# A change to a kernel

A Trainium2 kernel in raw Bass. Each change is traced through the code before it is run; then its result is given, and at the end why.

## The inputs

From the reference program:

~~~python
D_MODEL = 1024
BATCH = 1
SEQ = 256
DEPTH = 1
N_BRANCH = 4
BRANCH_WIDTH = 512
RWKV_HEADS = 8
RWKV_HEAD_DIM = BRANCH_WIDTH // RWKV_HEADS
RWKV_DECAY_RANK = 64
RWKV_ICL_RANK = 64
RWKV_VALUE_RANK = 32
RWKV_GATE_RANK = 128
RWKV_LNX_EPS = 64e-5
HGRN_HEADS = 4
HGRN_HEAD_DIM = BRANCH_WIDTH // HGRN_HEADS
MLSTM_HEADS = 4
MLSTM_HEAD_DIM = BRANCH_WIDTH // MLSTM_HEADS
CHUNK = 64
LRU_BLOCKS = 8
LRU_BLOCK_DIM = BRANCH_WIDTH // LRU_BLOCKS
LRU_C = 8.0
CONV_WIDTH = 4
N_EXPERTS = 32
TOP_K = 4
D_EXPERT = 1024
SWIGLU_LIMIT = 7.0
SWIGLU_ALPHA = 1.702
EXPERT_BLOCK = 128
D_PLE = 256
LN_EPS = 1e-5
NORM_EPS = 1e-6
DEEPNORM_ALPHA = (2 * DEPTH) ** 0.25
DEEPNORM_BETA = (8 * DEPTH) ** -0.25
RWKV_SPLITS = (BRANCH_WIDTH, BRANCH_WIDTH, BRANCH_WIDTH, RWKV_DECAY_RANK, RWKV_ICL_RANK, RWKV_GATE_RANK)
RWKV_COLS = 3 * BRANCH_WIDTH + RWKV_DECAY_RANK + RWKV_ICL_RANK + RWKV_GATE_RANK
HGRN_COLS = 4 * BRANCH_WIDTH
MLSTM_COLS = 4 * BRANCH_WIDTH + 2 * MLSTM_HEADS
def setup_inputs(seed=0):
    out = dict(first_inputs(seed))
    for name, value in second_inputs(seed + 1).items():
        if name != "x":
            out[name + "_2"] = value
    return out
def setup_inputs(seed=0):
    import zlib
    import numpy as np
    out = dict(_drawn_inputs(seed))
    spreads = {}
    factors = {'rwkv_w2': 2.7,
     'rwkv_lnx_b': 3.67,
     'mlstm_conv_b': 3.399,
     'mlstm_i_bias': 200.0,
     'lru_bx': 7.214,
     'lru_ba': 8.0,
     'expert_b_gu': 4.614,
     'expert_b_down': 3.439,
     'ev_a_q_norm_2': 8.0,
     'ev_a_k_norm_2': 8.0,
     'od_c_q_norm_2': 8.0,
     'od_c_k_norm_2': 8.0,
     'od_c_sinks_2': 8.0,
     'od_d_scale_2': 3.005}
    for name, (base, spread) in spreads.items():
        noise = np.random.default_rng([zlib.crc32(name.encode()), seed]).standard_normal(out[name].shape)
        drawn = base * np.exp(spread * noise) if base else spread * noise
        out[name] = jnp.asarray(drawn.astype(out[name].dtype))
    for name, factor in factors.items():
        out[name] = (out[name] * factor).astype(out[name].dtype)
    return out
~~~

## The kernel

This version passes the check below. Parts that the changes do not touch are left out, as marked.

~~~python
from contextlib import ExitStack
import numpy as np
import concourse.bass as bass
from concourse import mybir
F32 = mybir.dt.float32
ALU = mybir.AluOpType
ACT = mybir.ActivationFunctionType
AX = mybir.AxisListType
P = 128
T1 = 256
META = 16
T2 = T1 + META
# ... lines 13 to 22 left out
RC = 16
# ... lines 24 to 94 left out
def constants():
    i = np.arange(P)
    c = {}
    c["eye"] = np.eye(P)
# ... lines 99 to 113 left out
    t = np.arange(T1)
    every = np.ones((P, 1))
    c["restart_rwkv"] = every * (t % RC != 0)
    c["restart_row"] = every * (t != 0)
    pair, tm, col_pair, col_tm = i // RC % 4, i % RC, i[:64] // RC, i[:64] % RC
# ... lines 119 to 124 left out
    levels = [np.eye(P)]
# ... lines 126 to 147 left out
    return {k: np.ascontiguousarray(v, dtype=np.float32) for k, v in c.items()}
CONST_SETS = {"all": ["eye", "ones", "ones_pair"],
# ... lines 150 to 154 left out
              "ret": ["rot", "cos", "sin", "ret_q", "ret_k"], "ret_heads": ["ret_mask", "head_gather", "head_spread"],
              "odd": ["swa_mask", "pool_inv", "pair_gather", "pair_spread"]}
class Signal:
    def __init__(self, sem, count=0):
        self.sem, self.posts, self.takes, self.turn, self.turn_post = sem, count, count, None, None
# ... lines 160 to 162 left out
    def post(self):
        self.posts += 1
        return self.sem, 1
    def take(self, n=1):
        self.takes += n
        return self.sem, self._value(self.takes, self.turn)
    def posted(self):
        return self.sem, self._value(self.posts, self.turn_post)
# ... lines 171 to 173 left out
    def begin(self, i, per, posts=False):
        if posts:
            self.turn_post, self._p0 = (i, per), self.posts
        else:
            self.turn, self._t0 = (i, per), self.takes
    def end(self, times, posts=False):
        if posts:
            per, self.turn_post = self.turn_post[1], None
            assert self.posts - self._p0 == per, (self.sem, "posts", self.posts - self._p0, per)
            self.posts = self._p0 + per * times
# ... lines 184 to 187 left out
def counters(signals):
    return [(q.posts, q.takes) for q in signals]
def set_counters(signals, saved):
    for q, (posts, takes) in zip(signals, saved):
        q.posts, q.takes = posts, takes
class Weights:
    def __init__(self, ring, loaded, used):
        self.ring, self.loaded, self.used, self.at, self.pending, self.turn = ring, loaded, used, 0, None, None
    def take(self, pe, n=1):
        chunk, place = divmod(self.at, CHUNK_TILES)
        slot = chunk % SLOTS
        assert place + n <= CHUNK_TILES
        if place == 0:
            uses = chunk // SLOTS + 1
            if self.turn is not None:
                uses = self.turn[0] * self.turn[1] + uses
            pe.wait_ge(self.loaded[slot], uses * 16)
            assert self.pending is None
            if chunk:
                self.pending = (chunk - 1) % SLOTS
        self.at += n
        return self.ring[:, slot, place * P:(place + n) * P]
# ... lines 210 to 215 left out
def recycle(K):
    K.spare += [(s.sem, s.posts) for s in K.counts if s.takes in (s.start, s.posts)]
    K.counts = []
def matmul(K, out, lhsT, rhs, start, stop, signal=None):
    ins = K.nc.tensor.matmul(out, lhsT, rhs, start=start, stop=stop)
    if signal is not None:
        ins.then_inc(*signal.post())
    elif K.weights.pending is not None:
        ins.then_inc(K.weights.used[K.weights.pending], 1)
        K.weights.pending = None
    return ins
def stream_linear(K, pe, n_out, x, k_tiles, tokens, ready, free, banks=(0, 1, 2, 3), side=None, x_ready=None):
# ... lines 228 to 247 left out
def linker(eng, chain):
    def then(ins):
        ins.then_inc(*chain.post())
        eng.wait_ge(*chain.posted())
    return then
class Norm:
    def __init__(self, K, st, name, x, out, lhsT, count, eps, mean=True, whole=False, banks=(4, 5)):
        self.K, self.x, self.out, self.lhsT, self.count, self.eps, self.mean, self.whole = \
# ... lines 256 to 290 left out
    def dve(self, dve, chain, last):
        K, c = self.K, 1.0 / self.count
        if self.mean:
            dve.drain().then_inc(*self.given.post())
            if self.whole:
                dve.wait_ge(*self.summed.take())
                dve.tensor_scalar(self.rstd[:, :], K.bank[self.banks[0]][:, 0:self.t], c, None, ALU.mult).then_inc(*chain.post())
                dve.wait_ge(*chain.posted())
                mean = self.rstd[:, :].rearrange("p (a t) -> p a t", a=1).to_broadcast([P, self.n, self.t])
                dve.tensor_tensor(out=self.out, in0=self.x, in1=mean, op=ALU.subtract).then_inc(*chain.post())
            else:
                parts = self._parts()
                dve.wait_ge(*self.summed.take(len(parts)))
                for b, i, m in parts:
                    dve.scalar_tensor_tensor(out=flat(self.out[:, i:i + m, :]), in0=K.bank[b][:, 0:m * self.t], scalar=-c,
                                             in1=flat(self.x[:, i:i + m, :]), op0=ALU.mult, op1=ALU.add).then_inc(*chain.post())
            dve.wait_ge(*chain.posted())
# ... lines 308 to 313 left out
        for b, i, m in parts:
# ... lines 315 to 317 left out
            ins.then_inc(*(self.var if (b, i, m) == parts[-1] else chain).post())
        dve.wait_ge(*self.root.take())
        dve.reciprocal(self.rstd[:, :], self.rstd[:, :]).then_inc(*chain.post())
        dve.wait_ge(*chain.posted())
# ... lines 322 to 325 left out
class HeadNorm:
    def __init__(self, K, st, name, n, squares, gather, spread, count, sum_bank, banks):
        self.K, self.n, self.squares, self.gather_by, self.spread_by, self.count, self.sum_bank, self.banks = \
            K, n, squares, gather, spread, count, sum_bank, banks
        self.rows = st.enter_context(K.nc.sbuf_tensor(name + "_head_rms", [HEAD_ROWS, T2], F32))
        self.squared, self.gathered, self.var, self.root, self.inverse, self.ready, self.free, self.chain = \
# ... lines 332 to 359 left out
def end_stage(K):
# ... lines 361 to 370 left out
        act.wait_ge(K.stage_done, 3 * n)
    @K.block.vector
    def _(dve):
        dve.drain().then_inc(K.stage_done, 1)
        dve.wait_ge(K.stage_done, 3 * n)
# ... lines 376 to 386 stand in the diff
    def _(pool):
        for dst, src in pairs:
            pool.dma_start(dst, src).then_inc(K.small_loaded, 16)
    K.small_loads += len(pairs)
def log_sigmoid(K, st, name, x, out):
# ... lines 392 to 396 left out
    def act_log(act, chain):
        act.wait_ge(*abs_ready.take())
        act.activation(a[:, :], a[:, :], ACT.Exp, scale=-1.0).then_inc(*chain.post())
        act.wait_ge(*chain.posted())
# ... lines 401 to 406 left out
def rwkv_branch(K):
    nc, block, bank, col = K.nc, K.block, K.bank, K.col
    T = T1
    y = K.y_branch[:, 0]
    with ExitStack() as st:
        def sb(name, shape):
            return st.enter_context(nc.sbuf_tensor("rwkv_" + name, shape, F32))
        con = load_constants(K, st, "rwkv")
        w2a2, g2 = sb("w2a2", [P, W]), sb("g2", [P, W])
        load(K, [(w2a2[:, :], K.dram["rwkv_w2a2"]), (g2[:, :], K.dram["rwkv_g2"])])
        loads = 16 * K.small_loads
# ... lines 418 to 425 stand in the diff
        with ExitStack() as middle:
            tw, sg, av, lw, kk, nrm, en = (middle.enter_context(nc.sbuf_tensor("rwkv_" + n, shape, F32)) for n, shape in (
                ("tanh_w", [64, T]), ("sig_g", [P, T]), ("a", [P, 4, T]), ("log_w", [P, 4, T]), ("kk", [P, 4, T]),
                ("kk_norm", [P, 4, T]), ("exp_neg", [P, 4, T])))
        bonus = sq
# ... lines 431 to 487 left out
        def _(dve):
# ... lines 489 to 507 left out
                ins = dve.tensor_tensor_scan(out=lsum[:, q, :], data0=con["restart_rwkv"][:, :], data1=lw[:, q, :],
                                             initial=0.0, op0=ALU.mult, op1=ALU.add)
                then(ins)
            dve.tensor_tensor(out=lprev[:, :, :], in0=lsum[:, :, :], in1=lw[:, :, :], op=ALU.subtract).then_inc(*sums_ready.post())
            for q in range(4):
                then(dve.tensor_scalar(kk[:, q, :], k[:, q, :], col("rwkv_k_k", q), None, ALU.mult))
# ... lines 514 to 520 stand in the diff
            then(dve.reciprocal(nrm[:, :, :], nrm[:, :, :]))
            then(dve.tensor_tensor(out=nrm[:, :, :], in0=kk[:, :, :], in1=nrm[:, :, :], op=ALU.mult))
            dve.wait_ge(*exps_ready.take())
            then(dve.scalar_tensor_tensor(out=at[:, :, :], in0=nrm[:, :, :], scalar=-1.0, in1=lprev[:, :, :], op0=ALU.mult, op1=ALU.mult))
            then(dve.tensor_tensor(out=bt[:, :, :], in0=nrm[:, :, :], in1=av[:, :, :], op=ALU.mult))
            then(dve.tensor_tensor(out=bt[:, :, :], in0=bt[:, :, :], in1=en[:, :, :], op=ALU.mult))
            then(dve.tensor_tensor(out=rt[:, :, :], in0=r, in1=ew[:, :, :], op=ALU.mult))
            then(dve.tensor_tensor(out=kk[:, :, :], in0=r, in1=kt[:, :, :], op=ALU.mult))
# ... lines 529 to 534 left out
            then(dve.tensor_tensor(out=kt[:, :, :], in0=kt[:, :, :], in1=en[:, :, :], op=ALU.mult))
# ... lines 536 to 538 left out
        rwkv_chunks(K, st, con, ops, ew, y)
# ... lines 540 to 557 left out
def rwkv_chunks(K, st, con, ops, ew, y):
    nc, block, bank = K.nc, K.block, K.bank
    NCH, R = T1 // RC, 64
    def sb(name, shape):
        return st.enter_context(nc.sbuf_tensor("rwkv_" + name, shape, F32))
    cur = sb("chunk", [P, 5, R])
    xar = sb("ar_by_pair", [P, 2, 4 * (R + RC)])
    state = sb("state", [P, 4, 64])
    mt_b, mt_k, m_b = sb("mt_b", [P, 2, R]), sb("mt_k", [P, 2, R]), sb("m_b", [P, R])
# ... lines 567 to 569 left out
    x1, x2, x4, x8 = (sb(n, [P, R]) for n in ("x1", "x2", "x4", "x8"))
    rhs, u, y_rows = sb("rhs", [P, 64]), sb("u", [P, 64]), sb("y_rows", [P, 64])
    to_pe, to_dve, rows_ready, rows_sb, y_sb, y_turned, y_done, chain = (
        new_signal(K, "rwc_" + n) for n in ("for_tensor", "for_vector", "rows_ready", "rows_sb", "y_rows", "y_turned", "y_done", "chain"))
    rows_too = rows_sb.reader()
    halves = (slice(0, 64), slice(64, P))
    eye = K.con["eye"]
    def product(out, lhsT, rhs, start=True, stop=True):
# ... lines 578 to 610 stand in the diff
            product(lambda h: bank[1][h, 0:R], lambda h: m2[h, :], lambda h: x1[h, :])
            product(lambda h: bank[2][h, 0:R], lambda h: m2t[h, :], lambda h: m2[h, :])
            product(lambda h: bank[3][h, 0:R], lambda h: m2[h, :], lambda h: m2t[h, :]).then_inc(*to_dve.post())
            v = lambda h: rows_vbk[h, 0, :]
            product(lambda h: bank[6][h, 0:64], lambda h: mt_k[h, 0, :], v, False, True).then_inc(*to_dve.post())
            product(lambda h: bank[7][h, 0:64], lambda h: mt_k[h, 1, :], v, False, False)
            growth = lambda h: bank[5][h, 0:256]
            by = lambda x: lambda h: x[h, :, :].rearrange("p a v -> p (a v)")
            pe.wait_ge(*to_pe.take())
            gate()
            product(lambda h: bank[0][h, 0:R], lambda h: m4t[h, :], lambda h: m4[h, :])
            product(lambda h: bank[1][h, 0:R], lambda h: m4[h, :], lambda h: x2[h, :]).then_inc(*to_dve.post())
            product(growth, lambda h: rows_vbk[h, 2, :], by(v_by), True, False)
# ... lines 624 to 638 stand in the diff
    @block.scalar
    def _(act):
        with act.Fori(0, NCH) as i:
            rows_ready.begin(i, 1)
            y_turned.begin(i, 2)
            y_done.begin(i, 1, posts=True)
            act.wait_ge(*rows_ready.take())
            act.activation(rows_vbk[:, :, :].rearrange("p a v -> p (a v)"), bank[3][:, 0:192], ACT.Copy).then_inc(*rows_sb.post())
            act.wait_ge(*y_turned.take())
            act.activation(y_rows[:, :], bank[7][:, 0:64], ACT.Copy).then_inc(*y_sb.post())
            act.wait_ge(*y_turned.take())
            act.activation(y[:, :, bass.ds(i * RC, RC)], bank[4][:, 0:64].rearrange("p (a t) -> p a t", a=4), ACT.Copy)\
               .then_inc(*y_done.post())
            rows_ready.end(NCH)
            y_turned.end(NCH)
            y_done.end(NCH, posts=True)
    @block.vector
    def _(dve):
        then = linker(dve, chain)
        then(dve.memset(xar[:, :, :], 0.0))
        then(dve.memset(state[:, :, :], 0.0))
# ... lines 660 to 676 stand in the diff
            dve.wait_ge(*rows_too.take())
            dve.tensor_tensor(out=v_by[:, :, :], in0=by_pair(rows_vbk[:, 0, :]), in1=pair, op=ALU.mult)
            dve.tensor_tensor(out=x1[:, :], in0=mt_b[:, 0, :], in1=con["rwkv_one"][:, :], op=ALU.add)
            dve.wait_ge(*to_dve.take())
            dve.tensor_copy(m2[:, :], bank[0][:, 0:R])
            dve.tensor_copy(m2t[:, :], bank[1][:, 0:R]).then_inc(*to_pe.post())
            dve.wait_ge(*to_dve.take())
            dve.tensor_tensor(out=x2[:, :], in0=x1[:, :], in1=bank[1][:, 0:R], op=ALU.add)
            dve.tensor_copy(m4[:, :], bank[2][:, 0:R])
            dve.tensor_copy(m4t[:, :], bank[3][:, 0:R]).then_inc(*to_pe.post())
            dve.wait_ge(*to_dve.take())
            dve.tensor_copy(rhs[:, :], bank[6][:, 0:64])
# ... lines 689 to 703 stand in the diff
        dve.wait_ge(*y_done.posted())
def hgrn_branch(K):
    nc, block, bank, col = K.nc, K.block, K.bank, K.col
    T = T1
    y = K.y_branch[:, 1]
    with ExitStack() as st:
        def sb(name, shape):
            return st.enter_context(nc.sbuf_tensor("hgrn_" + name, shape, F32))
        con = load_constants(K, st, "hgrn")
# ... lines 713 to 721 left out
        v_ready, v_free, inputs = new_signal(K, "hg_v_ready"), new_signal(K, "hg_v_free"), new_signal(K, "hg_inputs")
# ... lines 723 to 729 left out
        def _(pe):
            stream_linear(K, pe, 12, lambda kt: K.x[:, kt, 0:T], DT, T, z_ready, z_free)
            stream_tokens(K, pe, lambda kt: K.x[:, kt, :], [(0, P), (P, P)], 4, v_ready, v_free, (4, 5))
            for level in range(9):
                pe.wait_ge(*level_ready.take())
                if level < 8:
                    for h in range(4):
                        for b in range(2):
                            at = h * T + b * P
                            ins = nc.tensor.matmul(bank[(2 * h + b) // 4 + 2 * (level % 2)][:, (2 * h + b) % 4 * P:(2 * h + b) % 4 * P + P],
                                                   kl[:, at:at + P], ql[:, at:at + P], start=True, stop=True)
# ... lines 741 to 746 left out
            for h in range(4):
                o = bank[4 + h // 2][:, h % 2 * T:(h % 2 + 1) * T]
                cols = slice(h * P, (h + 1) * P)
# ... lines 750 to 755 left out
        def _(act):
# ... lines 757 to 764 left out
            act.activation(flat(k[:, :, :]), flat(f[:, :, :]), ACT.Sigmoid, scale=-1.0).then_inc(*inputs.post())
# ... lines 766 to 787 left out
        def _(dve):
# ... lines 789 to 792 left out
            dve.wait_ge(*inputs.take())
# ... lines 794 to 835 left out
def mlstm_branch(K):
    nc, block, bank, col = K.nc, K.block, K.bank, K.col
    T = T1
    y = K.y_branch[:, 2]
    with ExitStack() as st:
        def sb(name, shape):
            return st.enter_context(nc.sbuf_tensor("mlstm_" + name, shape, F32))
        con = load_constants(K, st, "mlstm")
        wg, gb = sb("w_gates", [P, DT, 8]), sb("gate_bias", [4, 2])
        load(K, [(wg[:, :, :], K.dram["mlstm_w_gates"]), (gb[:, :], K.dram["mlstm_gate_bias"])])
# ... lines 846 to 867 left out
        def _(pe):
            def side(n):
                if n == 3:
                    pe.wait_ge(K.small_loaded, loads)
                    for f in range(2):
                        for kt in range(DT):
                            ins = nc.tensor.matmul(bank[6 + f][0:4, 0:T], wg[:, kt, 4 * f:4 * f + 4], K.x[:, kt, 0:T],
                                                   start=kt == 0, stop=kt == DT - 1)
                        ins.then_inc(*gate_ready.post())
            stream_linear(K, pe, 12, lambda kt: K.x[:, kt, 0:T], DT, T, z_ready, z_free, side=side)
            pe.wait_ge(*rows_ready.take())
            for b in range(2):
                nc.tensor.transpose(bank[2][:, 4 * b:4 * b + 4], gs[:, b * P:(b + 1) * P], K.con["eye"][0:4, 0:4])
# ... lines 881 to 884 left out
            stream_tokens(K, pe, lambda kt: K.x[:, kt, :], [(0, P), (P, P)], 4, v_ready, v_free, (0, 1))
# ... lines 886 to 978 left out
def lru_branch(K):
    nc, block, bank, col = K.nc, K.block, K.bank, K.col
    T = T1
    y = K.y_branch[:, 3]
    with ExitStack() as st:
        def sb(name, shape):
            return st.enter_context(nc.sbuf_tensor("lru_" + name, shape, F32))
        wx = sb("wx_wa", [P, 8, P])
        load(K, [(wx[:, :, :], K.dram["lru_w"])])
# ... lines 988 to 1000 left out
        def _(pe):
            def gate(j):
                if j >= 4:
                    pe.wait_ge(*g_free.take())
                nc.tensor.matmul(bank[4 + j % 4][:, 0:T], wx[:, j, :], xc[:, j % 4, :], start=True, stop=True).then_inc(*g_ready.post())
            def side(n):
# ... lines 1007 to 1009 left out
                if n >= 12:
                    gate(n - 12)
            stream_linear(K, pe, 8, lambda kt: K.x[:, kt, 0:T], DT, T, z_ready, z_free, side=side)
            for j in range(4, 8):
                gate(j)
# ... lines 1015 to 1060 left out
def merge(K):
    nc, block, bank, col = K.nc, K.block, K.bank, K.col
    T = T1
    with ExitStack() as st:
        def sb(name, shape):
            return st.enter_context(nc.sbuf_tensor("merge_" + name, shape, F32))
        gate, prod = sb("gate", [P, 2, T]), sb("product", [P, 2, T])
# ... lines 1068 to 1092 left out
        def _(act):
            for i in range(4 * DT):
# ... lines 1095 to 1097 left out
                act.activation(gate[:, i % 2, :], bank[i % 2][:, 0:T], ACT.Sigmoid).then_inc(*g_sb.post())
# ... lines 1099 to 1101 left out
        def _(dve):
            then = linker(dve, link)
            for i in range(4 * DT):
# ... lines 1105 to 1108 left out
                dve.tensor_tensor(out=dst, in0=bank[2 + i % 2][:, 0:T], in1=gate[:, i % 2, :], op=ALU.mult).then_inc(*b_free.post())
# ... lines 1110 to 1127 left out
def router_and_ple(K):
    nc, block, bank = K.nc, K.block, K.bank
    T = T1
    with ExitStack() as st:
        def sb(name, shape):
            return st.enter_context(nc.sbuf_tensor("router_" + name, shape, F32))
        rw, rb = sb("w", [P, DT, NE]), sb("bias", [P, NE])
        p_in, bd = sb("p", [P, 2, T]), sb("b_down", [NE, D])
        load(K, [(rw[:, :, :], K.dram["router_w"]), (rb[:, :], K.dram["router_b"]), (p_in[:, :, :], K.dram["p"]),
# ... lines 1137 to 1143 left out
        con = load_constants(K, st, "router")
# ... lines 1145 to 1150 left out
        def _(pe):
# ... lines 1152 to 1158 left out
            for b in range(2):
                for half in range(2):
                    for k in range(4):
                        ins = nc.tensor.transpose(bank[4 + half][:, k * P:(k + 1) * P], K.x[:, 4 * half + k, b * P:(b + 1) * P], K.con["eye"][:, :])
# ... lines 1163 to 1165 left out
            nc.tensor.matmul(bank[6][:, 0:NE], con["before"][:, :], K.chosen[:, 0, 0:NE], start=True, stop=True)
            nc.tensor.matmul(bank[6][:, NE:2 * NE], K.con["ones"][:, :], K.chosen[:, 0, 0:NE], start=True, stop=False)
            nc.tensor.matmul(bank[6][:, NE:2 * NE], con["before"][:, :], K.chosen[:, 1, 0:NE], start=False, stop=True)
# ... lines 1169 to 1173 left out
                ins = nc.tensor.transpose(bank[4][0:NE, b * P:(b + 1) * P], K.gates_rows[:, b, 0:NE], K.con["eye"][:, :])
# ... lines 1175 to 1232 left out
def experts(K):
    nc, block, bank = K.nc, K.block, K.bank
    T, S, HW = T1, SLOTS_SMALL, D // 2
    with ExitStack() as st:
        def sb(name, shape):
            return st.enter_context(nc.sbuf_tensor("expert_" + name, shape, F32))
        con = load_constants(K, st, "experts")
        bgu = sb("b_gu", [NE, 2 * D])
        load(K, [(bgu[:, :], K.dram["expert_b_gu"])])
# ... lines 1242 to 1246 left out
        gate, sg, h = sb("gate_part", [P, 4, HW]), sb("sigmoid", [P, 4, HW]), sb("hidden", [P, 4, HW])
# ... lines 1248 to 1252 left out
        assert K.weights.at % (CHUNK_TILES * SLOTS) == 0
        LINKS = 6
        rows = (slice(0, S), slice(S, 2 * S))
        def both(eng, i, signals, body):
            tokens = eng.value_load(K.load_of[0:1, bass.ds(i, 1)], min_val=0, max_val=T)
            saved, at, pending = counters(signals), K.weights.at, K.weights.pending
# ... lines 1259 to 1262 left out
            if eng is nc.tensor:
                K.weights.at, K.weights.pending = at, pending
# ... lines 1265 to 1288 left out
        def _(pe):
            eye = K.con["eye"][:, :]
# ... lines 1291 to 1296 left out
            def turn_next(pe):
                pe.wait_ge(*xs_sb.take())
                for j in range(4):
                    ins = nc.tensor.transpose(bank[4][:, j * P:(j + 1) * P], xs[:, j * P:(j + 1) * P], eye)
                ins.then_inc(*xt_ready.post())
            def few(pe):
# ... lines 1303 to 1307 left out
                for b in range(2):
                    nc.tensor.transpose(bank[2][:, b * P:(b + 1) * P], spread[:, b, :, :].rearrange("p a s -> p (a s)"), eye)
                gather_next(pe)
                pe.wait_ge(*h_ready.take())
                for j in range(4):
                    ins = nc.tensor.transpose(bank[5][:, j * P:(j + 1) * P], h[:, 0, j * P:(j + 1) * P], eye)
# ... lines 1314 to 1322 left out
            def many(pe):
# ... lines 1324 to 1331 left out
                for b in range(2):
                    for k in range(DT):
                        ins = nc.tensor.transpose(bank[2 * b + k // 4][:, k % 4 * P:(k % 4 + 1) * P], h[:, 2 * b + k // 4, k % 4 * P:(k % 4 + 1) * P], eye)
# ... lines 1335 to 1344 left out
            with pe.Fori(0, NE) as i:
                for q, n in taken:
                    q.begin(i, n)
# ... lines 1348 to 1352 left out
            K.weights.at += EXPERT_TILES * (NE - 1)
        @block.scalar
        def _(act):
# ... lines 1356 to 1358 left out
            def few(act):
                act.wait_ge(*gate_sb.take())
                act.activation(sg[:, 0, :], gate[:, 0, :], ACT.Sigmoid, scale=1.702).then_inc(*sig_ready.post())
# ... lines 1362 to 1366 left out
            def many(act):
                act.wait_ge(*gate_sb.take())
                act.activation(flat(sg[:, :, :]), flat(gate[:, :, :]), ACT.Sigmoid, scale=1.702).then_inc(*sig_ready.post())
# ... lines 1370 to 1380 left out
            with act.Fori(0, NE) as i:
                for q, n in taken:
                    q.begin(i, n)
# ... lines 1384 to 1387 left out
        def _(dve):
# ... lines 1389 to 1391 left out
            def even_out(dve, before):
                while link.posts < before + LINKS:
                    dve.memset(pad[:, link.posts - before:link.posts - before + 1], 0.0).then_inc(*link.post())
# ... lines 1395 to 1398 left out
            def select_next(dve, e):
                dve.tensor_copy(sel[:, :], K.con["eye"][0:NE, e].to_broadcast([NE, P])).then_inc(*sel_ready.post())
            def few(dve, e, after):
                before = link.posts
# ... lines 1403 to 1408 left out
                dve.tensor_scalar(gate[:, 0, :], bank[0][:, :], 7.0, None, ALU.min).then_inc(*gate_sb.post())
                dve.wait_ge(*sig_ready.take())
                then(dve.tensor_tensor(out=gate[:, 0, :], in0=gate[:, 0, :], in1=sg[:, 0, :], op=ALU.mult))
                dve.wait_ge(*up_ready.take())
                then(dve.tensor_scalar(h[:, 0, :], bank[1][:, :], 7.0, -7.0, ALU.min, ALU.max))
                dve.scalar_tensor_tensor(out=h[:, 0, :], in0=h[:, 0, :], scalar=1.0, in1=gate[:, 0, :], op0=ALU.add, op1=ALU.mult)\
# ... lines 1415 to 1425 left out
            def many(dve, e, after):
                before = link.posts
# ... lines 1428 to 1430 left out
                for n in range(4):
                    ins = dve.tensor_scalar(gate[:, n, :], bank[n][:, :], 7.0, None, ALU.min)
                ins.then_inc(*gate_sb.post())
                dve.wait_ge(*sig_ready.take())
                then(dve.tensor_tensor(out=flat(gate[:, :, :]), in0=flat(gate[:, :, :]), in1=flat(sg[:, :, :]), op=ALU.mult))
# ... lines 1436 to 1439 left out
                dve.scalar_tensor_tensor(out=flat(h[:, :, :]), in0=flat(h[:, :, :]), scalar=1.0, in1=flat(gate[:, :, :]), op0=ALU.add, op1=ALU.mult)\
# ... lines 1441 to 1452 left out
            pick_next(dve, slice(0, 1))
            select_next(dve, slice(0, 1))
            dve.wait_ge(*gathered.take())
            dve.tensor_copy(xs[:, :], bank[3][:, :]).then_inc(*xs_sb.post())
            with dve.Fori(0, NE) as i:
                e, after = bass.ds(i, 1), bass.ds(i + 1, 1)
                for q, n in taken:
                    q.begin(i, n)
                link.begin(i, LINKS, posts=True)
# ... lines 1462 to 1465 left out
                link.end(NE, posts=True)
    end_stage(K)
def second_norm(K):
    nc, block, bank, col = K.nc, K.block, K.bank, K.col
    with ExitStack() as st:
        ln = Norm(K, st, "l2", K.acc[:, :, :], K.acc[:, :, :], K.con["ones"][:, :], D, 1e-5, whole=True)
        link, normed = new_signal(K, "l2_dve_chain"), new_signal(K, "l2_normed")
        load(K, [(K.x[:, :, 0:META], K.dram["meta"])])
# ... lines 1474 to 1476 left out
        def _(pe):
            for j in range(DT):
                for b in range(2):
                    ins = nc.tensor.transpose(bank[j // 2][:, j % 2 * T1 + b * P:j % 2 * T1 + (b + 1) * P], K.moe[:, b, j * P:(j + 1) * P],
                                              K.con["eye"][:, :])
# ... lines 1482 to 1509 left out
        self.K = K
# ... lines 1511 to 1540 left out
def swiglu(K, gain, layer, last=False):
    nc, block, bank = K.nc, K.block, K.bank
    T = T2
    name = f"{gain[:4]}_{layer}"
    with ExitStack() as st:
        def sb(n, shape):
            return st.enter_context(nc.sbuf_tensor(name + n, shape, F32))
# ... lines 1548 to 1591 left out
class Attention:
    def __init__(self, K, st, name, q, k, v, mask, out, sink=None):
        self.K, self.q, self.k, self.v, self.mask, self.out, self.sink = K, q, k, v, mask, out, sink
        sb = lambda n, s: st.enter_context(K.nc.sbuf_tensor(name + n, s, F32))
# ... lines 1596 to 1598 left out
        self.s_ready, self.max_ready, self.e_ready, self.p_ready, self.t_ready, self.pt_ready, self.o_ready, self.o_free, self.chain, self.ac = \
# ... lines 1600 to 1603 left out
    def tensor(self, pe):
        K, nc, bank = self.K, self.K.nc, self.K.bank
# ... lines 1606 to 1609 left out
        def values(n):
# ... lines 1611 to 1615 left out
            for kt, (k0, kn) in enumerate(Q3):
                ins = nc.tensor.matmul(bank[4 + n % 2][r:r + 64, 0:qn], self.v(h, kt)[0:kn, :], self.pt[0:kn, n % 2, kt, 0:qn],
                                       start=kt == 0, stop=kt == 2)
# ... lines 1619 to 1621 left out
        for n, (h, qt, q0, qn) in enumerate(all_turns):
            pe.wait_ge(*self.p_ready.take())
            for kt, (k0, kn) in enumerate(Q3):
                ins = nc.tensor.transpose(bank[2 + n % 2][0:kn, kt * P:kt * P + qn], self.p[0:qn, n % 2, k0:k0 + kn], K.con["eye"][0:qn, 0:qn])
# ... lines 1626 to 1632 left out
    def scalar(self, act):
        K, bank = self.K, self.K.bank
        all_turns = self.turns()
        def turned(n):
# ... lines 1637 to 1641 left out
            else:
                for kt in range(2):
                    act.activation(self.pt[:, b, kt, 0:qn], bank[2 + b][:, kt * P:kt * P + qn], ACT.Copy)
# ... lines 1645 to 1655 left out
    def vector(self, dve):
        K, bank = self.K, self.K.bank
        then = linker(dve, self.chain)
# ... lines 1659 to 1690 left out
def even_mixer(K):
    nc, block, bank, col = K.nc, K.block, K.bank, K.col
    T = T2
    with ExitStack() as outer:
        def sb(st, name, shape):
            return st.enter_context(nc.sbuf_tensor("even_" + name, shape, F32))
        y = sb(outer, "y", [P, 12, T])
# ... lines 1698 to 1704 stand in the diff
            score, gains = sb(st, "score", [P, 3, T]), sb(st, "gains", [P, 2])
            aqk, av = sb(st, "aq_ak", [P, 8, T]), sb(st, "av", [P, 3, W])
            heads = HeadNorm(K, st, "ev", 8, y[:, 4:12], con["pair_gather"], con["pair_spread"], 64, 6, (4, 5))
# ... lines 1708 to 1713 stand in the diff
            early.close()
            z_ready, z_free, v_ready, v_free, iw_ready = (new_signal(K, "ev_" + n) for n in ("z_ready", "z_free", "v_ready", "v_free", "iw"))
            z_sb, v_sb = z_free.reader(), v_free.reader()
            ix_ready, ix_free, link, masks, qk_ready = (new_signal(K, "ev_" + n) for n in ("index_ready", "index_free", "dve_chain", "masks", "qk_ready"))
            attn = Attention(K, st, "dsa", lambda h: aqk[64 * (h % 2):64 * (h % 2) + 64, h // 2, :],
                             lambda h: aqk[64 * (h % 2):64 * (h % 2) + 64, 4 + h // 2, :],
                             lambda h, kt: av[:, kt, 64 * h:64 * h + 64], lambda qt: score[:, qt, :], y)
            @block.tensor
            def _(pe):
                def index_scores(n):
# ... lines 1724 to 1726 left out
                    rr = slice(64 * (h % 2), 64 * (h % 2) + 64)
# ... lines 1728 to 1806 left out
        retention(K, ret_con, bq, bg, bv, y)
        out_projection(K, "ev", y, 12)
def retention(K, con, bqk, bg, bv, y):
    nc, block, bank = K.nc, K.block, K.bank
    T = T2
    with ExitStack() as st:
        def sb(name, shape):
            return st.enter_context(nc.sbuf_tensor("ret_" + name, shape, F32))
        rotation_loads = 16 * K.small_loads
        con = dict(con, **load_constants(K, st, "ret_heads"))
# ... lines 1817 to 1819 left out
        r_ready, r_free, rotated, s_ready, s_sb, o_ready, o_free, link, normed = \
            (new_signal(K, "re_" + n) for n in ("turned", "turned_read", "rotated", "scores_ready", "scores_sb", "out_ready", "out_free", "chain", "normed"))
# ... lines 1822 to 1825 left out
        def _(pe):
# ... lines 1827 to 1834 left out
            def scores(h):
                rr = slice(64 * (h % 2), 64 * (h % 2) + 64)
# ... lines 1837 to 1892 left out
    block, bank = K.block, K.bank
# ... lines 1894 to 1910 left out
def odd_mixer(K):
    nc, block, bank, col = K.nc, K.block, K.bank, K.col
    T = T2
    with ExitStack() as st:
        def sb(name, shape):
            return st.enter_context(nc.sbuf_tensor("odd_" + name, shape, F32))
        con = load_constants(K, st, "odd")
        gains, sinks, dmix = sb("gains", [P, 2]), sb("sinks", [P, 8]), sb("d_mix", [P, 4, P])
        load(K, [(gains[:, :], K.dram["od_gains"]), (sinks[:, :], K.dram["od_sinks"]), (dmix[:, :, :], K.dram["od_mix"])])
# ... lines 1920 to 1927 left out
        z_ready, z_free, v_ready, v_free, link = (new_signal(K, "od_" + n) for n in ("z_ready", "z_free", "v_ready", "v_free", "chain"))
# ... lines 1929 to 1931 left out
        attn = Attention(K, st, "swa", lambda h: cqk[64 * (h % 2):64 * (h % 2) + 64, h // 2, :],
                         lambda h: cqk[64 * (h % 2):64 * (h % 2) + 64, 4 + h // 4, :],
                         lambda h, kt: cv[:, kt, 64 * (h // 4):64 * (h // 4) + 64],
# ... lines 1935 to 2000 left out
SMALL = {"rwkv_w2a2": (P, W), "rwkv_g2": (P, W), "mlstm_w_gates": (P, DT, 8), "mlstm_gate_bias": (4, 2), "lru_w": (P, 8, P),
         "router_w": (P, DT, NE), "router_b": (P, NE), "p": (P, 2, T1), "expert_b_down": (NE, D), "expert_b_gu": (NE, 2 * D), "meta": (P, DT, META),
         "ev_w_iw": (P, DT, 8), "ev_gains": (P, 2), "od_gains": (P, 2), "od_sinks": (P, 8), "od_mix": (P, 4, P)}
def build(nc, upto=len(STAGES)):
    K = Kernel()
    K.nc = nc
# ... lines 2007 to 2009 left out
    x_in = dram("x_t", (P, DT, T1))
    cols_in = dram("columns", (P, N_COLS))
    K.dram = {n: dram("in_" + n, s) for n, s in SMALL.items()}
    K.const_dram = {n: dram("const_" + n, v.shape) for n, v in constants().items()}
    out = dram("out_t", (P, DT, T1), "ExternalOutput")
    with ExitStack() as ctx:
        def sb(name, shape):
            return ctx.enter_context(nc.sbuf_tensor(name, shape, F32))
        sem = lambda name: ctx.enter_context(nc.semaphore(name))
        K.new_semaphore, K.spare, K.counts = sem, [], []
        K.bank = [ctx.enter_context(nc.psum_tensor(f"bank{i}", [P, 512], F32)) for i in range(8)]
        ring = sb("weight_ring", [P, SLOTS, CHUNK_TILES * P])
        K.x = sb("x", [P, DT, T2])
        K.cols = sb("columns_sb", [P, N_COLS])
        K.col = lambda name, j: K.cols[:, COL_AT[name] + j:COL_AT[name] + j + 1]
        loaded = [sem(f"weights_loaded{i}") for i in range(SLOTS)]
        used = [sem(f"weights_used{i}") for i in range(SLOTS)]
        K.weights = Weights(ring, loaded, used)
        K.small_loaded, K.small_loads = sem("small_loaded"), 0
        K.x_loaded, K.cols_loaded, K.stage_done, stored = sem("x_loaded"), sem("cols_loaded"), sem("stage_done"), sem("stored")
        K.stages = 0
        K.rms = RmsOfX(K, ctx)
        K.block = ctx.enter_context(nc.Block())
        @K.block.sync
        def _(sp):
            sp.dma_start(K.x[:, :, 0:T1], x_in).then_inc(K.x_loaded, 16)
# ... lines 2036 to 2038 left out
            with sp.Fori(1, K_ROUNDS[0]) as i:
                for slot in range(SLOTS):
                    sp.wait_ge(used[slot], i)
                    sp.dma_start(ring[:, slot, :], stream[bass.ds(i * SLOTS + slot, 1), :, :].rearrange("a p n -> (a p) n"))\
                        .then_inc(loaded[slot], 16)
        K.con = {c: sb("c_" + c, [P, K.const_dram[c].shape[1]]) for c in CONST_SETS["all"]}
        load(K, [(K.con[c][:, :], K.const_dram[c]) for c in CONST_SETS["all"]])
        with ExitStack() as first:
            K.y_branch = first.enter_context(nc.sbuf_tensor("y_branches", [P, 4, WT, T1], F32))
            for s in STAGES[:min(upto, 5)]:
                s(K)
        with ExitStack() as moe:
            K.gates = moe.enter_context(nc.sbuf_tensor("gates", [NE, T1], F32))
# ... lines 2052 to 2055 left out
            K.acc = moe.enter_context(nc.sbuf_tensor("moe_sum", [P, DT, T1], F32))
# ... lines 2057 to 2067 left out
def layout(inputs):
    a = {k: np.asarray(v) for k, v in inputs.items()}
    kt = lambda w: w.reshape(-1, P, w.shape[-1]).transpose(1, 0, 2)
# ... lines 2071 to 2075 left out
    at = 0
    for name, idx, ks, cols, order in tile_groups():
        w = src[name] if name in src else a[name] if idx is None else a[name][idx]
        for c0 in range(0, 1):
# ... lines 2080 to 2084 left out
            for q, (k, c) in enumerate(seq):
                t = at + q
                stream[t // CHUNK_TILES, :, t % CHUNK_TILES, :] = w[k * P:(k + 1) * P, c:c + P]
            at += n
    arrays = {"weight_stream": stream.reshape(N_CHUNKS, P, CHUNK_TILES * P)}
    arrays["x_t"] = a["x"][0].T.reshape(DT, P, T1).transpose(1, 0, 2)
    arrays["columns"] = np.concatenate([a[n].reshape(-1, P).T for n, _ in COLUMNS], 1)
    small = {
        "rwkv_w2a2": np.concatenate([a["rwkv_w2"][0], a["rwkv_a2"][0]], 0), "rwkv_g2": a["rwkv_g2"][0],
        "mlstm_w_gates": kt(a["w_in_first"][:, 1792 + 2048 + 2048:1792 + 2048 + 2056]),
        "mlstm_gate_bias": np.stack([a["mlstm_i_bias"][0], a["mlstm_f_bias"][0]], 1),
        "router_w": kt(a["router_w"][0]), "router_b": np.broadcast_to(a["router_b"][0], (P, NE)),
        "p": a["p"][0, 0].T.reshape(2, P, T1).transpose(1, 0, 2), "expert_b_down": a["expert_b_down"][0],
        "expert_b_gu": a["expert_b_gu"][0],
        "meta": a["meta_tokens_2"].T.reshape(DT, P, META).transpose(1, 0, 2),
        "ev_w_iw": kt(ev[:, 2112:2120]),
# ... lines 2101 to 2110 left out
    arrays.update({"in_" + n: v for n, v in small.items()})
    arrays.update({"const_" + n: v for n, v in constants().items()})
    return {k: np.ascontiguousarray(v) for k, v in arrays.items()}
def kernel(**inputs):
# ... lines 2115 to 2117 left out
    arrays = layout(inputs)
# ... lines 2119 to 2121 left out
    return np.ascontiguousarray(y.transpose(1, 0, 2).reshape(D, T1).T.reshape(1, T1, D))
~~~

## The check

Each version is built for the chip and then run in the instruction-level simulator with its race detector on. The run must end, and the outputs must be finite and agree with the reference within bounds. A version can fail by a data race, a semaphore race, a deadlock, NaN or inf, wrong values, a read of memory that it has not written, or a refusal by the build. The simulator fills memory that was never written with NaN and refuses most reads of bytes that still belong to an earlier tile. The race detector takes semaphore waits and drains, with what follows from them, as order. Queue order serves between TensorE's matmuls and transposes, except in the row-tile case below; on another engine it does not order a compute instruction's write after an earlier compute instruction's read, whatever the distance. It also counts as data races, when nothing orders them, two engines on one PSUM bank and 32-partition quadrant, reads included; two matmuls from different row tiles of one tiling mode into one bank and quadrant; and two Pool instructions in which different Q7 cores both read or both write the same 16 partitions, the cores being counted from each operand's start partition. A wait on an engine's compute instruction covers its earlier compute instructions. Most reads of SBUF or PSUM bytes last written under another tensor's name are refused, padding included.

## Change 1, to the kernel above

~~~diff
--- before.py
+++ after.py
@@ -376,11 +376,16 @@
     @K.block.gpsimd
     def _(pool):
         pool.wait_ge(K.stage_done, 3 * n)
-def load_constants(K, st, name):
+def constant_buffers(K, st, name):
     out = {}
     for c in CONST_SETS[name]:
         out[c] = st.enter_context(K.nc.sbuf_tensor(f"c_{name}_{c}", [P, K.const_dram[c].shape[1]], F32))
-    load(K, [(out[c][:, :], K.const_dram[c]) for c in CONST_SETS[name]])
+    return out
+def fill_constants(K, out):
+    load(K, [(buffer[:, :], K.const_dram[c]) for c, buffer in out.items()])
+def load_constants(K, st, name):
+    out = constant_buffers(K, st, name)
+    fill_constants(K, out)
     return out
 def load(K, pairs):
     @K.block.gpsimd
@@ -418,8 +423,8 @@
         zs = sb("shifted", [P, 14, T])
         g, lsum, lprev, sq = (sb(n, [P, 4, T]) for n in ("g", "log_sum", "log_prev", "kk_sq"))
         ew = lsum
-        ops = sb("chunk_inputs", [P, 5, 4, T])
-        at, rt, bt, kt = (ops[:, n] for n in range(4))
+        ops = sb("chunk_inputs", [P, 5, 4, T + RC])
+        at, rt, bt, kt = (ops[:, n, :, 0:T] for n in range(4))
         with ExitStack() as early:
             z = early.enter_context(nc.sbuf_tensor("rwkv_z", [P, 14, T + 1], F32))
             diff = early.enter_context(nc.sbuf_tensor("rwkv_diff", [P, T], F32))
@@ -514,7 +519,7 @@
             dve.tensor_tensor(out=sq[:, :, :], in0=kk[:, :, :], in1=kk[:, :, :], op=ALU.mult).then_inc(*sq_ready.post())
             for q in range(4):
                 then(dve.tensor_scalar(kt[:, q, :], av[:, q, :], -1.0, col("rwkv_k_a", q), ALU.add, ALU.mult))
-            then(dve.tensor_copy(ops[:, 4], v))
+            then(dve.tensor_copy(ops[:, 4, :, 0:T], v))
             then(dve.scalar_tensor_tensor(out=kt[:, :, :], in0=kt[:, :, :], scalar=1.0, in1=k, op0=ALU.add, op1=ALU.mult))
             dve.wait_ge(*nrm_ready.take())
             then(dve.tensor_scalar(nrm[:, :, :], nrm[:, :, :], 1e-12, None, ALU.max))
@@ -578,33 +583,37 @@
         for h in halves:
             ins = nc.tensor.matmul(out(h), lhsT(h), rhs(h), start=start, stop=stop)
         return ins
-    def gate():
-        nc.tensor.matmul(bank[0][0:32, 511:512], eye[:, 0:32], eye[:, 0:1], start=True, stop=True)
+    def gate(b=0):
+        nc.tensor.matmul(bank[b][0:32, 511:512], eye[:, 0:32], eye[:, 0:1], start=True, stop=True)
     @block.tensor
     def _(pe):
-        with pe.Fori(0, NCH) as i:
-            to_pe.begin(i, 7)
-            rows_sb.begin(i, 1)
-            y_sb.begin(i, 1)
-            pe.wait_ge(*to_pe.take())
+        def products_of_inputs():
             gate()
             ar = lambda h: cur[h, 0:2, :].rearrange("p a n -> p (a n)")
             product(lambda h: bank[0][h, 0:2 * R], lambda h: cur[h, 2, :], ar)
             product(lambda h: bank[1][h, 0:2 * R], lambda h: cur[h, 3, :], ar)
             product(lambda h: bank[2][h, 0:R], lambda h: cur[h, 0, :], lambda h: cur[h, 2, :]).then_inc(*to_dve.post())
+        def rows_by_step():
             for n, x in enumerate((4, 2, 3)):
                 ins = product(lambda h: bank[3][h, n * 64:(n + 1) * 64], lambda h: cur[h, x, :], lambda h: eye[h, h])
             ins.then_inc(*rows_ready.post())
+        pe.wait_ge(*to_pe.take())
+        products_of_inputs()
+        rows_by_step()
+        with pe.Fori(0, NCH) as i:
+            to_pe.begin(i, 7)
+            rows_sb.begin(i, 1)
+            y_sb.begin(i, 1)
             of_state = lambda a, p, first: product(lambda h: bank[6 + a][h, 0:64], lambda h: xar[h, a, p * R:(p + 1) * R],
                                                    lambda h: state[h, p, :], first, False)
-            for p in range(4):
-                of_state(1, p, p == 0)
             pe.wait_ge(*to_pe.take())
             gate()
             product(lambda h: bank[0][h, 0:R], lambda h: mt_b[h, 0, :], lambda h: m_b[h, :])
             product(lambda h: bank[1][h, 0:R], lambda h: m_b[h, :], lambda h: mt_b[h, 0, :]).then_inc(*to_dve.post())
             for p in range(4):
                 of_state(0, p, p == 0)
+            for p in range(4):
+                of_state(1, p, p == 0)
             pe.wait_ge(*to_pe.take())
             pe.wait_ge(*rows_sb.take())
             gate()
@@ -624,15 +633,17 @@
             pe.wait_ge(*to_pe.take())
             gate()
             product(lambda h: bank[1][h, 0:R], lambda h: m8[h, :], lambda h: x4[h, :]).then_inc(*to_dve.post())
+            pe.wait_ge(*to_pe.take(2))
+            gate()
+            product(lambda h: bank[6][h, 0:64], lambda h: x8[h, :], lambda h: rhs[h, :]).then_inc(*to_dve.post())
+            products_of_inputs()
             pe.wait_ge(*to_pe.take())
             gate()
-            product(lambda h: bank[6][h, 0:64], lambda h: x8[h, :], lambda h: rhs[h, :]).then_inc(*to_dve.post())
-            pe.wait_ge(*to_pe.take())
-            gate()
+            product(lambda h: bank[7][h, 0:64], lambda h: mt_b[h, 1, :], lambda h: u[h, :], False, True).then_inc(*y_turned.post())
             product(growth, lambda h: rows_vbk[h, 1, :], by(u_by), False, True).then_inc(*to_dve.post())
-            product(lambda h: bank[7][h, 0:64], lambda h: mt_b[h, 1, :], lambda h: u[h, :], False, True).then_inc(*y_turned.post())
+            rows_by_step()
             pe.wait_ge(*y_sb.take())
-            gate()
+            gate(4)
             product(lambda h: bank[4][h, 0:64], lambda h: y_rows[h, :], lambda h: eye[h, h]).then_inc(*y_turned.post())
             for q in (to_pe, rows_sb, y_sb):
                 q.end(NCH)
@@ -660,17 +671,19 @@
         pair = con["rwkv_pair"][:, :].rearrange("p (a v) -> p a v", a=4)
         def by_pair(x):
             return x.rearrange("p (a v) -> p a v", a=1).to_broadcast([P, 4, 64])
-        with dve.Fori(0, NCH) as i:
-            to_dve.begin(i, 8)
-            rows_too.begin(i, 1)
-            chain.begin(i, 2, posts=True)
-            now = bass.ds(i * RC, RC)
+        then(dve.memset(ops[:, :, :, T1:T1 + RC], 0.0))
+        def inputs(now):
             for a in range(2):
                 own = xar[:, a, :].rearrange("p (a n) -> p a n", a=4)[:, :, 0:RC]
                 dve.tensor_copy(own, ops[:, a, :, now])
             dve.tensor_copy(cur[:, :, :].rearrange("p n (q t) -> p (n q) t", t=RC),
                             ops[:, :, :, now].rearrange("p n q t -> p (n q) t")).then_inc(*to_pe.post())
-            dve.wait_ge(*to_dve.take())
+        inputs(slice(0, RC))
+        dve.wait_ge(*to_dve.take())
+        with dve.Fori(0, NCH) as i:
+            to_dve.begin(i, 8)
+            rows_too.begin(i, 1)
+            chain.begin(i, 3, posts=True)
             then(dve.tensor_tensor(out=flat(mt_b[:, :, :]), in0=bank[0][:, 0:2 * R], in1=con["rwkv_before"][:, :], op=ALU.mult))
             dve.tensor_tensor(out=flat(mt_k[:, :, :]), in0=bank[1][:, 0:2 * R], in1=con["rwkv_before"][:, :], op=ALU.mult)
             dve.tensor_tensor(out=m_b[:, :], in0=bank[2][:, 0:R], in1=con["rwkv_after"][:, :], op=ALU.mult).then_inc(*to_pe.post())
@@ -689,15 +702,16 @@
             dve.wait_ge(*to_dve.take())
             dve.tensor_tensor(out=x4[:, :], in0=x2[:, :], in1=bank[1][:, 0:R], op=ALU.add)
             dve.tensor_copy(m8[:, :], bank[0][:, 0:R]).then_inc(*to_pe.post())
+            inputs(bass.ds(i * RC + RC, RC))
             dve.wait_ge(*to_dve.take())
             dve.tensor_tensor(out=x8[:, :], in0=x4[:, :], in1=bank[1][:, 0:R], op=ALU.add).then_inc(*to_pe.post())
             dve.wait_ge(*to_dve.take())
             dve.tensor_copy(u[:, :], bank[6][:, 0:64])
             dve.tensor_tensor(out=u_by[:, :, :], in0=by_pair(bank[6][:, 0:64]), in1=pair, op=ALU.mult).then_inc(*to_pe.post())
-            dve.wait_ge(*to_dve.take())
+            dve.wait_ge(*to_dve.take(2))
             then(dve.tensor_tensor(out=flat(state[:, :, :]), in0=flat(state[:, :, :]), in1=bank[5][:, 0:256], op=ALU.add))
             decay = ew[:, :, bass.ds(i * RC + RC - 1, 1)].to_broadcast([P, 4, 64])
-            dve.tensor_tensor(out=state[:, :, :], in0=state[:, :, :], in1=decay, op=ALU.mult)
+            then(dve.tensor_tensor(out=state[:, :, :], in0=state[:, :, :], in1=decay, op=ALU.mult))
             to_dve.end(NCH)
             rows_too.end(NCH)
             chain.end(NCH, posts=True)
@@ -1698,7 +1712,7 @@
         bq = sb(outer, "bq_bk", [P, 8, T])
         bg = sb(outer, "bg", [P, 8, T])
         bv = sb(outer, "bv", [P, 3, D])
-        ret_con = load_constants(K, outer, "ret")
+        ret_con = constant_buffers(K, outer, "ret")
         with ExitStack() as st:
             con = load_constants(K, st, "even")
             early = ExitStack()
@@ -1708,6 +1722,7 @@
             wiw = sb(early, "w_iw", [P, DT, 8])
             load(K, [(wiw[:, :, :], K.dram["ev_w_iw"]), (gains[:, :], K.dram["ev_gains"])])
             loads = 16 * K.small_loads
+            fill_constants(K, ret_con)
             hn, iq = sb(early, "hn", [P, DT, T]), sb(early, "iq_ik", [P, 5, T])
             iw = sb(early, "iw", [P, 3, 8])
             work, r, top = sb(early, "work", [P, T]), sb(early, "relu", [P, 2, T]), sb(early, "top", [P, 8])
~~~

### Trace

1. The diff, hunk by hunk.
- `load_constants` splits into `constant_buffers` (allocates) and `fill_constants` (Pool DMAs on `K.small_loaded`).
- `ops` grows from 4x256 to 4x272 columns per input; `at, rt, bt, kt` become `ops[:, n, :, 0:T]`.
- The `v` copy goes to `ops[:, 4, :, 0:T]`.
- PE: `gate(b)`; `products_of_inputs` (banks 0, 1, 2, post `to_dve`) and `rows_by_step` (bank 3, post `rows_ready`) run once before the loop, then near the end of each trip for the next chunk. `of_state(1)` moves behind the first `to_dve` post of the trip.
- PE tail: `take(2)`, new order of the bank 7 and `growth` products, `gate(4)`.
- DVE: pad memset, `inputs(now)` ahead of the loop and after `m8`, `chain` 3 per trip, `take(2)`, `then` on the decay.
- `even_mixer`: `ret_con` is only allocated at its old place; its DMAs come after `loads = 16 * K.small_loads`.

2. Semaphore counts in the chunk loop. `to_pe` posts per trip: `m_b`, `m2t`, `m4t`, `m8`, inputs, `x8`, `u_by` = 7; PE takes 1+1+1+1+2+1 = 7. One post and one take precede the loop; totals are 113 and 113. `to_dve` posts per trip: bank 1, bank 3, bank 6, bank 1, `m8` product, `u`, inputs, growth = 8; DVE takes six singles and `take(2)` = 8. Totals are 129 and 129. `chain` has `mt_b`, state add, decay = 3, matching `chain.begin(i, 3, posts=True)`.

3. Does the surplus post of `rows_ready` spoil a recycled semaphore? It receives 17, and ACT takes 16. `recycle` keeps a semaphore only where `s.takes in (s.start, s.posts)`. Traced posts are start+2. The take branch of `end` is left out, so its effect on posts cannot be read. With posts untouched, takes start+16 match neither value and it is not reused. That part stays with unseen lines.

4. Can `inputs(next)` overwrite `cur` or `xar` under PE? `inputs` runs on DVE after the waits for `x2`, `rhs` and `x4`. The post for `x2` sits on the bank 3 product, after both `of_state` groups, which read `xar`; `cur` was last read by `rows_by_step`, before the loop or at the end of the previous trip. PE products between `m8` and `x8` read only `m8`, `x4`, `rows_vbk` and `v_by`. Closed by `dve.wait_ge(*to_dve.take())` before `x2`.

5. Banks 0 to 2 when `products_of_inputs` runs early: the last DVE readers are `m8` (bank 0), `x8` (bank 1) and `m4` (bank 2). PE stands behind `pe.wait_ge(*to_pe.take(2))`, which in trip 0 is value 1+6 = 7, the `x8` post. So all three reads have ended. DVE then reads bank 6 for `u` while PE writes banks 0 to 2, which is no shared bank.

6. The later `gate()` before the bank 7 product writes bank 0 column 511. DVE reads the new bank 0 only after `take(2)`, and the growth post in that count follows the gate. The gate after `y_sb` could meet DVE reading bank 0, and it is now `gate(4)`. Bank 4's last reader is ACT's `y` copy of the previous trip, which precedes the `y_sb` post on ACT, and a wait covers earlier instructions. No conflict.

7. Bank 3 is rewritten by `rows_by_step` after the `u` wait: ACT's copy is covered by `rows_sb`, and DVE's `m4t` read by its post. `rows_vbk` is rewritten by ACT only after `rows_ready`, which follows PE's last use of it. Bank 7's start in the next trip follows `y_sb`. Accumulations in banks 5, 6 and 7 keep one start each. `state` is written with `then` before the `m_b` post that PE awaits ahead of `of_state`.

8. The last trip, i = 15: `bass.ds(256 ...)` reads columns 256 to 271, written by `then(dve.memset(ops[:, :, :, T1:T1 + RC], 0.0))` under `ops`. In bounds, finite and ordered. The `(n q)` merge still holds, with strides 4x272 and 272. Hidden uses of `at` and `kt` cannot be judged. Growth is 1,280 bytes per partition; no total can be formed.

9. Now `even_mixer`. Let S be the DMAs issued before its `fill_constants`, so `loads` = 16·S. The "ret" set has five buffers: rot, cos, sin, ret_q, ret_k. Previously those five were issued first and were inside S. Now they come after it, and `load` is only `for dst, src in pairs: pool.dma_start(dst, src).then_inc(K.small_loaded, 16)`, with no Pool wait between one call and the next.

10. Can the wait for 16·S be met without all of the first S landing? The Trainium skill's DMA page says that completion is not ordered by issue, that each of up to 16 engines adds its own 1, and that transfers in flight sharing a semaphore can fill one another's count. Here, 80 increments of the five ret transfers can arrive while `ev_w_iw`, `ev_gains` or an "even" constant still lacks some. With, say, 16·S − 8 early counts and 8 from rot, the wait passes with eight shares of an earlier load missing. So different increments can meet one wait.

11. Does any line keep the ret DMAs back until that wait has passed? The printed route on Pool is: even constants, `wiw` and `gains`, then the ret buffers, all in one queue. Pool's only printed wait is `pool.wait_ge(K.stage_done, 3 * n)` in `end_stage`, which lies before this stage's loads or after the stage. Hidden lines 1728 to 1806 hold the consumers; the value `loads` is printed and would be unused otherwise, though the waits themselves are not seen.

12. Is this pattern present elsewhere? In `rwkv_branch`, `loads` is taken after every load of the stage, so full counts are awaited. In `retention`, `rotation_loads` precedes the "ret_heads" load; formerly the count it names was already reached in the even stage, through `loads`. Now the five ret DMAs lie outside `loads`, so on the printed lines nothing in the even stage awaits them. If the ret_heads DMAs start while ret ones are in flight, `rotation_loads` can be met by mixed increments too. A second place of the same fault.

13. Weighing. The rwkv rework balances in counts, banks and buffers. The fault met first is in `even_mixer`: a shared `small_loaded` wait at a partial count, with later DMAs on the same semaphore in flight. A read of an unlanded constant would be the data-race side of the same fault, but the semaphore condition comes first, at the wait. The forecast is a semaphore race; doubt remains in how the detector treats DMAs of one queue and in the hidden consumers.

Verdict before the run: it fails with a semaphore race (chance of passing: 24 in 100).

### Result

The version failed with a semaphore race.

~~~text
SemaphoreRace: DVE (I-5576) waits for semaphore $112 small_loaded >= 480, which can be met by Pool (I-4630) (incremented it to 416), Pool (I-4631) (incremented it to 432), Pool (I-4632) (incremented it to 448), Pool (I-4635) (incremented it to 464), Pool (I-4636) (incremented it to 480) and also by Pool (I-4639) (incremented it to 496), Pool (I-4640) (incremented it to 512), Pool (I-4641) (incremented it to 528), Pool (I-4642) (incremented it to 544), Pool (I-4643) (incremented it to 560): on hardware the wait may pass after either.
~~~

## Trying a fix

Steps 9 to 12 found it: DVE's wait for 480 counts I-4635 and I-4636, yet the five ret DMAs, I-4639 to I-4643, can fill it. Pool must await each batch before issuing the next; doing so in `load` also covers `rotation_loads` against the ret_heads DMAs.

~~~diff
--- before.py
+++ after.py
@@ -389,6 +389,8 @@
     return out
 def load(K, pairs):
+    earlier = 16 * K.small_loads
     @K.block.gpsimd
     def _(pool):
+        pool.wait_ge(K.small_loaded, earlier)
         for dst, src in pairs:
             pool.dma_start(dst, src).then_inc(K.small_loaded, 16)
~~~

Each batch's increments are now ordered after every earlier batch's, so a wait at a batch boundary can no longer be met by later DMAs. The Pool waits name only DMAs already issued, so they cannot deadlock, and no buffer or signal count changes. The remaining risk is a reader of a ret buffer that relies on the old `loads` wait in the left-out lines; `rotation_loads` likely covers those readers. Chance of passing: 85 in 100.

The patched version passed the check.

The pass confirms that Pool's wait in `load` orders the ret increments after the counted ones; the patched version was not run on a chip. It cures the fault but adds more order than needed. "Pool must await each batch" is too strong: a wait before the ret DMAs and one before the ret_heads DMAs would do. Given up is overlap between batches, as in `rwkv_branch`. That `rotation_loads` covers the ret readers rests on left-out lines.

## Why change 1 failed

The deciding rule is on the Trainium skill's DMA page: transfers in flight on one semaphore fill one another's count, and only the full increment means that data has landed. An increment that a wait did not count is safe once it is ordered after those it counted. In the passing kernel `load_constants(K, outer, "ret")` came first, inside `loads`.

Results on a chip could be wrong too: that page reports stale data on trn2 from such sharing. What these consumers would read was not run.

The trace in hindsight. Steps 9 to 11 decided it, and they hold. Recounted: 113 and 129 for `to_pe` and `to_dve`, 7 for the `x8` post, 1,280 bytes, and 80 ret increments all hold; S, left symbolic, is 30. Step 11 took the consumers' wait from left-out lines; the message supplies it, on DVE. Step 12's second place, `rotation_loads`, was shown by no run; the same wait in `load` now stands before the ret_heads DMAs, so that route is closed. Step 3's recycling doubt also rested on left-out lines; the patched version, which keeps the chunk loop, passed.

To carry over. When loads that share one semaphore are reordered around a saved wait value, check that every later load on that semaphore is ordered either after that wait or after the landing of the loads that it counts; one of the two is enough.
